# Placement and ordering of the decode step's new key columns in the NSA selected-key and window-key buffers within the attention loop

A Trainium2 kernel in raw Bass, reviewed for correctness before it was run.

## The reference

~~~python
import numpy as np
import jax, jax.numpy as jnp
from jax import lax
D_MODEL = 1024
BATCH = 1
SEQ = 512
DEPTH = 1
DEC_BATCH = 8
DEC_SEQ = 1
PAST_LEN = 256
PAGE_SIZE = 128
HEAD_DIM = 64
H_FOX = 8
H_NSA = 8
H_KV = 2
GQA_GROUP = H_NSA // H_KV
W_FOX = H_FOX * HEAD_DIM
W_NSA = H_NSA * HEAD_DIM
W_KV = H_KV * HEAD_DIM
D_FF = 2816
CMP_STRIDE = 16
CMP_LEN = 32
CMP_RATIO = CMP_LEN // CMP_STRIDE
CMP_HIDDEN = HEAD_DIM
SLC_LEN = 64
SLC_TOPN = 16
WINDOW = 512
ROPE_THETA = 10000.0
Q_BLOCK = 128
EPS = 1e-6
NEG = -1e30
FORCE_SCORE = 1e4
N_PAGES = PAST_LEN // PAGE_SIZE
N_POOL = (5 * DEC_BATCH * N_PAGES + 3) // 4
WIN_BUF = min(WINDOW, PAST_LEN)
IN_SPLITS = (W_FOX, W_FOX, W_FOX, H_FOX, W_NSA, 6 * W_KV, 3 * H_NSA)
IN_COLS = W_FOX * 3 + H_FOX + W_NSA + 6 * W_KV + 3 * H_NSA
kernel_name = 'hymba_fox_nsa_macaron_decode_step'
def rmsnorm(x, g):
    xf = x.astype(jnp.float32)
    y = xf * lax.rsqrt(jnp.mean(xf * xf, axis=-1, keepdims=True) + EPS)
    return (y * g.astype(jnp.float32)).astype(x.dtype)
def swiglu(x, wg, wu, wd):
    return (jax.nn.silu(x @ wg) * (x @ wu)) @ wd
def half_ffn(x, g_pre, wg, wu, wd, g_post):
    return x + 0.5 * rmsnorm(swiglu(rmsnorm(x, g_pre), wg, wu, wd), g_post)
def rope(x, pos):
    half = HEAD_DIM // 2
    inv = ROPE_THETA ** (-jnp.arange(half, dtype=jnp.float32) / half)
    ang = pos.astype(jnp.float32)[:, None] * inv[None, :]
    cos = jnp.cos(ang)[None, :, None, :]
    sin = jnp.sin(ang)[None, :, None, :]
    xf = x.astype(jnp.float32)
    x1, x2 = xf[..., :half], xf[..., half:]
    return jnp.concatenate([x1 * cos - x2 * sin, x2 * cos + x1 * sin], axis=-1).astype(x.dtype)
def blocked_over_queries(fn, *xs):
    n_q = xs[0].shape[1]
    qb = min(Q_BLOCK, n_q)
    nb = -(-n_q // qb)
    pad = nb * qb - n_q
    def split(x):
        x = jnp.pad(x, [(0, 0), (0, pad)] + [(0, 0)] * (x.ndim - 2), mode='edge')
        x = x.reshape(x.shape[0], nb, qb, *x.shape[2:])
        return jnp.moveaxis(x, 1, 0)
    out = lax.map(lambda a: fn(*a), tuple(split(x) for x in xs))
    out = jnp.moveaxis(out, 0, 1)
    out = out.reshape(out.shape[0], nb * qb, *out.shape[3:])
    return out[:, :n_q]
def project(n, w_in, b_f, pos):
    B, T = n.shape[:2]
    cuts, acc = [], 0
    for s in IN_SPLITS[:-1]:
        acc += s
        cuts.append(acc)
    parts = jnp.split(n @ w_in, cuts, axis=-1)
    fq = parts[0].reshape(B, T, H_FOX, HEAD_DIM)
    fk = parts[1].reshape(B, T, H_FOX, HEAD_DIM)
    fv = parts[2].reshape(B, T, H_FOX, HEAD_DIM)
    logf = jax.nn.log_sigmoid(parts[3].astype(jnp.float32) + b_f.astype(jnp.float32))
    nq = rope(parts[4].reshape(B, T, H_NSA, HEAD_DIM), pos)
    kvraw = parts[5].reshape(B, T, 3, 2, H_KV, HEAD_DIM)
    ks = rope(kvraw[:, :, :, 0].reshape(B, T, 3 * H_KV, HEAD_DIM), pos).reshape(B, T, 3, H_KV, HEAD_DIM)
    nkv = jnp.stack([ks, kvraw[:, :, :, 1]], axis=3).reshape(B, T, 6, H_KV, HEAD_DIM)
    ng = jax.nn.sigmoid(parts[6].reshape(B, T, H_NSA, 3))
    return fq, fk, fv, logf, nq, nkv, ng
def fox_attention(q, k, v, cum, qpos):
    L = k.shape[1]
    kpos = jnp.arange(L, dtype=jnp.int32)
    cum_t = jnp.swapaxes(cum, 1, 2)
    scale = HEAD_DIM ** -0.5
    def blk(qb_, pb):
        p = pb[0]
        s = jnp.einsum('bqhd,bkhd->bhqk', qb_, k, preferred_element_type=jnp.float32) * scale
        s = s + jnp.take(cum_t, p, axis=2)[..., None] - cum_t[:, :, None, :]
        s = jnp.where(kpos[None, None, None, :] <= p[None, None, :, None], s, NEG)
        a = jax.nn.softmax(s, axis=-1).astype(v.dtype)
        return jnp.einsum('bhqk,bkhd->bqhd', a, v)
    return blocked_over_queries(blk, q, qpos[None, :])
def compress(x, w1, w2, pe):
    B, L = x.shape[:2]
    n_ch = L // CMP_STRIDE
    n_cmp = n_ch - CMP_RATIO + 1
    seg = CMP_STRIDE * HEAD_DIM
    ch = x[:, :n_ch * CMP_STRIDE].reshape(B, n_ch, CMP_STRIDE, H_KV, HEAD_DIM)
    ch = jnp.swapaxes(ch, 2, 3).reshape(B, n_ch, H_KV, seg)
    hid = pe.reshape(-1) @ w1
    for r in range(CMP_RATIO):
        hid = hid + ch[:, r:r + n_cmp] @ w1[r * seg:(r + 1) * seg]
    return jax.nn.gelu(hid) @ w2
def nsa_attention(q, g, kv, kw, pw0, qpos, wk1, wk2, pek, wv1, wv2, pev):
    B, L = kv.shape[:2]
    dtype = kv.dtype
    scale = HEAD_DIM ** -0.5
    kc = compress(kv[:, :, 0], wk1, wk2, pek)
    vc = compress(kv[:, :, 1], wv1, wv2, pev)
    n_cmp = kc.shape[1]
    cmp_start_np = np.arange(n_cmp) * CMP_STRIDE
    cmp_end_np = cmp_start_np + CMP_LEN - 1
    n_slc = -(-L // SLC_LEN)
    slc_start_np = np.arange(n_slc) * SLC_LEN
    overlap = jnp.asarray(((cmp_start_np[None, :] <= (slc_start_np + SLC_LEN - 1)[:, None])
                           & (cmp_end_np[None, :] >= slc_start_np[:, None])).astype(np.float32))
    cmp_end = jnp.asarray(cmp_end_np.astype(np.int32))
    slc_start = jnp.asarray(slc_start_np.astype(np.int32))
    pad = n_slc * SLC_LEN - L
    def to_blocks(x):
        x = jnp.pad(x, ((0, 0), (0, pad), (0, 0), (0, 0)))
        return x.reshape(B, n_slc, SLC_LEN, H_KV, HEAD_DIM).transpose(0, 3, 1, 2, 4)
    kb = to_blocks(kv[:, :, 2])
    vb = to_blocks(kv[:, :, 3])
    n_sel = min(SLC_TOPN, n_slc)
    Lw = kw.shape[1]
    gather = jax.vmap(jax.vmap(lambda blocks, ids: blocks[ids]))
    blk_ids = jnp.arange(n_slc, dtype=jnp.int32)
    in_blk = jnp.arange(SLC_LEN, dtype=jnp.int32)
    def blk(qb_, gb, pb):
        p = pb[0]
        nq = p.shape[0]
        qg = qb_.reshape(B, nq, H_KV, GQA_GROUP, HEAD_DIM)
        s = jnp.einsum('bqhgd,bnhd->bhgqn', qg, kc, preferred_element_type=jnp.float32) * scale
        ok = cmp_end[None, :] <= p[:, None]
        a_cmp = jnp.where(ok, jax.nn.softmax(jnp.where(ok, s, NEG), axis=-1), 0.0)
        o_cmp = jnp.einsum('bhgqn,bnhd->bqhgd', a_cmp.astype(dtype), vc)
        imp = jnp.einsum('bhgqn,jn->bhqj', a_cmp, overlap)
        qblk = p // SLC_LEN
        forced = (blk_ids[None, :] == 0) | (blk_ids[None, :] == qblk[:, None]) | (blk_ids[None, :] == qblk[:, None] - 1)
        valid = slc_start[None, :] <= p[:, None]
        score = jnp.where(valid, jnp.where(forced, FORCE_SCORE, imp), -1.0)
        _, idx = lax.top_k(score, n_sel)
        ksel = gather(kb, idx)
        vsel = gather(vb, idx)
        tpos = idx[..., None] * SLC_LEN + in_blk
        s = jnp.einsum('bqhgd,bhqnld->bhgqnl', qg, ksel, preferred_element_type=jnp.float32) * scale
        s = jnp.where((tpos <= p[:, None, None])[:, :, None], s, NEG)
        a = jax.nn.softmax(s.reshape(B, H_KV, GQA_GROUP, nq, n_sel * SLC_LEN), axis=-1)
        a = a.reshape(B, H_KV, GQA_GROUP, nq, n_sel, SLC_LEN).astype(dtype)
        o_slc = jnp.einsum('bhgqnl,bhqnld->bqhgd', a, vsel)
        sw = min(Lw, WINDOW - 1 + nq)
        start = jnp.clip(p[0] - (WINDOW - 1) - pw0, 0, Lw - sw)
        kwin = lax.dynamic_slice_in_dim(kw, start, sw, axis=1)
        wpos = pw0 + start + jnp.arange(sw, dtype=jnp.int32)
        s = jnp.einsum('bqhgd,bkhd->bhgqk', qg, kwin[:, :, 0], preferred_element_type=jnp.float32) * scale
        dist = p[:, None] - wpos[None, :]
        s = jnp.where((dist >= 0) & (dist < WINDOW), s, NEG)
        a = jax.nn.softmax(s, axis=-1).astype(dtype)
        o_win = jnp.einsum('bhgqk,bkhd->bqhgd', a, kwin[:, :, 1])
        o = jnp.stack([o_cmp, o_slc, o_win], axis=-1).reshape(B, nq, H_NSA, HEAD_DIM, 3)
        return jnp.einsum('bqhdc,bqhc->bqhd', o, gb.astype(o.dtype))
    return blocked_over_queries(blk, q, g, qpos[None, :])
def merge_groups(o_fox, o_nsa, g_fox, g_nsa, w_out):
    B, T = o_fox.shape[:2]
    of = rmsnorm(o_fox.reshape(B, T, W_FOX), g_fox)
    on = rmsnorm(o_nsa.reshape(B, T, W_NSA), g_nsa)
    return jnp.concatenate([of, on], axis=-1) @ w_out
def setup_inputs(seed: int = 0) -> dict:
    key = jax.random.key(seed)
    ks = iter(jax.random.split(key, 40))
    f32 = jnp.float32
    def nrm(shape, scale):
        return scale * jax.random.normal(next(ks), shape, f32)
    def gain(n):
        return 1.0 + nrm((DEPTH, n), 0.05)
    return {
        'x_prompt': nrm((BATCH, SEQ, D_MODEL), 1.0),
        'x_sample': nrm((DEC_BATCH, DEC_SEQ, D_MODEL), 1.0),
        'cache_fox_kv': nrm((DEPTH, N_POOL, PAGE_SIZE, 2, H_FOX, HEAD_DIM), 1.0),
        'cache_fox_logf': jax.nn.log_sigmoid(2.0 + nrm((DEPTH, N_POOL, PAGE_SIZE, H_FOX), 1.0)),
        'cache_nsa_kv': nrm((DEPTH, N_POOL, PAGE_SIZE, 4, H_KV, HEAD_DIM), 1.0),
        'state_nsa_win_kv': nrm((DEPTH, DEC_BATCH, WIN_BUF, 2, H_KV, HEAD_DIM), 1.0),
        'page_table': jax.random.permutation(next(ks), N_POOL)[:DEC_BATCH * N_PAGES].reshape(DEC_BATCH, N_PAGES).astype(jnp.int32),
        'g_ffn1_pre': gain(D_MODEL),
        'w_ffn1_gate': nrm((DEPTH, D_MODEL, D_FF), D_MODEL ** -0.5),
        'w_ffn1_up': nrm((DEPTH, D_MODEL, D_FF), D_MODEL ** -0.5),
        'w_ffn1_down': nrm((DEPTH, D_FF, D_MODEL), D_FF ** -0.5),
        'g_ffn1_post': gain(D_MODEL),
        'g_mix_pre': gain(D_MODEL),
        'w_in': nrm((DEPTH, D_MODEL, IN_COLS), D_MODEL ** -0.5),
        'b_fox_f': 2.0 + nrm((DEPTH, H_FOX), 0.1),
        'w_cmpk_1': nrm((DEPTH, CMP_LEN * HEAD_DIM, CMP_HIDDEN), (CMP_LEN * HEAD_DIM) ** -0.5),
        'w_cmpk_2': nrm((DEPTH, CMP_HIDDEN, HEAD_DIM), CMP_HIDDEN ** -0.5),
        'pe_cmpk': nrm((DEPTH, CMP_LEN, HEAD_DIM), 0.1),
        'w_cmpv_1': nrm((DEPTH, CMP_LEN * HEAD_DIM, CMP_HIDDEN), (CMP_LEN * HEAD_DIM) ** -0.5),
        'w_cmpv_2': nrm((DEPTH, CMP_HIDDEN, HEAD_DIM), CMP_HIDDEN ** -0.5),
        'pe_cmpv': nrm((DEPTH, CMP_LEN, HEAD_DIM), 0.1),
        'g_fox_out': gain(W_FOX),
        'g_nsa_out': gain(W_NSA),
        'w_out': nrm((DEPTH, W_FOX + W_NSA, D_MODEL), (W_FOX + W_NSA) ** -0.5),
        'g_mix_post': gain(D_MODEL),
        'g_ffn2_pre': gain(D_MODEL),
        'w_ffn2_gate': nrm((DEPTH, D_MODEL, D_FF), D_MODEL ** -0.5),
        'w_ffn2_up': nrm((DEPTH, D_MODEL, D_FF), D_MODEL ** -0.5),
        'w_ffn2_down': nrm((DEPTH, D_FF, D_MODEL), D_FF ** -0.5),
        'g_ffn2_post': gain(D_MODEL),
    }
def reference(x_prompt, x_sample, cache_fox_kv, cache_fox_logf, cache_nsa_kv, state_nsa_win_kv, page_table,
              g_ffn1_pre, w_ffn1_gate, w_ffn1_up, w_ffn1_down, g_ffn1_post, g_mix_pre, w_in, b_fox_f,
              w_cmpk_1, w_cmpk_2, pe_cmpk, w_cmpv_1, w_cmpv_2, pe_cmpv, g_fox_out, g_nsa_out, w_out,
              g_mix_post, g_ffn2_pre, w_ffn2_gate, w_ffn2_up, w_ffn2_down, g_ffn2_post):
    f32 = jnp.float32
    pos_p = jnp.arange(SEQ, dtype=jnp.int32)
    pos_s = PAST_LEN + jnp.arange(DEC_SEQ, dtype=jnp.int32)
    win_p_keep = min(WINDOW, SEQ)
    win_s_keep = min(WINDOW, PAST_LEN + DEC_SEQ)
    yp, ys = x_prompt, x_sample
    fkv_p, flf_p, nkv_p, win_p = [], [], [], []
    fkv_s, flf_s, nkv_s, win_s = [], [], [], []
    for l in range(DEPTH):
        ffn1 = (g_ffn1_pre[l], w_ffn1_gate[l], w_ffn1_up[l], w_ffn1_down[l], g_ffn1_post[l])
        ffn2 = (g_ffn2_pre[l], w_ffn2_gate[l], w_ffn2_up[l], w_ffn2_down[l], g_ffn2_post[l])
        cmp_w = (w_cmpk_1[l], w_cmpk_2[l], pe_cmpk[l], w_cmpv_1[l], w_cmpv_2[l], pe_cmpv[l])
        hp = half_ffn(yp, *ffn1)
        fq, fk, fv, logf, nq, nkv, ng = project(rmsnorm(hp, g_mix_pre[l]), w_in[l], b_fox_f[l], pos_p)
        o_fox = fox_attention(fq, fk, fv, jnp.cumsum(logf, axis=1), pos_p)
        o_nsa = nsa_attention(nq, ng, nkv[:, :, :4], nkv[:, :, 4:], 0, pos_p, *cmp_w)
        hp = hp + rmsnorm(merge_groups(o_fox, o_nsa, g_fox_out[l], g_nsa_out[l], w_out[l]), g_mix_post[l])
        yp = half_ffn(hp, *ffn2)
        fkv_p.append(jnp.stack([fk, fv], axis=2))
        flf_p.append(logf)
        nkv_p.append(nkv[:, :, :4])
        win_p.append(nkv[:, SEQ - win_p_keep:, 4:])
        hs = half_ffn(ys, *ffn1)
        fq, fk, fv, logf, nq, nkv, ng = project(rmsnorm(hs, g_mix_pre[l]), w_in[l], b_fox_f[l], pos_s)
        past_fkv = cache_fox_kv[l][page_table].reshape(DEC_BATCH, PAST_LEN, 2, H_FOX, HEAD_DIM)
        past_lf = cache_fox_logf[l][page_table].reshape(DEC_BATCH, PAST_LEN, H_FOX)
        k_all = jnp.concatenate([past_fkv[:, :, 0], fk], axis=1)
        v_all = jnp.concatenate([past_fkv[:, :, 1], fv], axis=1)
        cum = jnp.cumsum(jnp.concatenate([past_lf.astype(f32), logf], axis=1), axis=1)
        o_fox = fox_attention(fq, k_all, v_all, cum, pos_s)
        past_nkv = cache_nsa_kv[l][page_table].reshape(DEC_BATCH, PAST_LEN, 4, H_KV, HEAD_DIM)
        kv_all = jnp.concatenate([past_nkv, nkv[:, :, :4]], axis=1)
        kw_all = jnp.concatenate([state_nsa_win_kv[l], nkv[:, :, 4:]], axis=1)
        o_nsa = nsa_attention(nq, ng, kv_all, kw_all, PAST_LEN - state_nsa_win_kv.shape[2], pos_s, *cmp_w)
        hs = hs + rmsnorm(merge_groups(o_fox, o_nsa, g_fox_out[l], g_nsa_out[l], w_out[l]), g_mix_post[l])
        ys = half_ffn(hs, *ffn2)
        fkv_s.append(jnp.stack([fk, fv], axis=2))
        flf_s.append(logf)
        nkv_s.append(nkv[:, :, :4])
        win_s.append(kw_all[:, kw_all.shape[1] - win_s_keep:])
    new_fox_kv_prompt = jnp.stack(fkv_p, axis=0)
    new_fox_logf_prompt = jnp.stack(flf_p, axis=0)
    new_nsa_kv_prompt = jnp.stack(nkv_p, axis=0)
    new_win_kv_prompt = jnp.stack(win_p, axis=0)
    new_fox_kv_sample = jnp.stack(fkv_s, axis=0)
    new_fox_logf_sample = jnp.stack(flf_s, axis=0)
    new_nsa_kv_sample = jnp.stack(nkv_s, axis=0)
    new_win_kv_sample = jnp.stack(win_s, axis=0)
    return (yp, ys, new_fox_kv_prompt, new_fox_logf_prompt, new_nsa_kv_prompt, new_win_kv_prompt,
            new_fox_kv_sample, new_fox_logf_sample, new_nsa_kv_sample, new_win_kv_sample)
_drawn_inputs = setup_inputs
def setup_inputs(seed=0):
    import zlib
    import numpy as np
    out = dict(_drawn_inputs(seed))
    spreads = {}
    factors = {'pe_cmpk': 6.755, 'g_ffn2_post': 3.722}
    for name, (base, spread) in spreads.items():
        noise = np.random.default_rng([zlib.crc32(name.encode()), seed]).standard_normal(out[name].shape)
        drawn = base * np.exp(spread * noise) if base else spread * noise
        out[name] = __import__('jax').numpy.asarray(drawn.astype(out[name].dtype))
    for name, factor in factors.items():
        out[name] = (out[name] * factor).astype(out[name].dtype)
    return out
~~~

## The kernel before

This version failed with a data race:

~~~text
RaceCondition: Single-core race (core 0)
WRITE(KD_154) without proper synchronization with prior op READ(TR_89) that updates t_stored1 to 48, but this WRITE only waited on t_stored1 >= 32. The prior op is SDMA packets on HWDGE queue of Activation (qActDynamicHW) engines 0,1,2,3,4,5,6,7,8,9,10,11,12,13,14,15 (#13 on engine 0).
Prior Instruction I-1938 : ACT DMACopy wait:S[projected]>=22 out=[dt.float32@out_nsa_set+199680:[[520, 128], [1, 520]]] in=[dt.float32@TR_89_set+520:[[2080, 128], [1, 520]]] queue=qActDynamicHW mode=Copy oob_is_err=True cce_op=AluOpType.bypass single_packet=False ant_dge_precooked=True  update:S[t_stored1]+=16
Current Instruction I-4017 : DVE TensorCopy out=[dt.float32@KD_154_set+256:[[2056, 128], [257, 8]]] in=[dt.float32@nk_new_61_set:[[16, 128], [1, 8]]] 
~~~

Parts that the change does not touch are left out, as marked.

~~~python
from contextlib import ExitStack
import numpy as np
import concourse.bass as bass
from concourse import mybir
F32 = mybir.dt.float32
F32R = mybir.dt.float32r
BF16 = mybir.dt.bfloat16
I32 = mybir.dt.int32
ALU = mybir.AluOpType
ACT = mybir.ActivationFunctionType
AX = mybir.AxisListType
P = 128
D_MODEL, SEQ, DEC, PAST, PAGE = 1024, 512, 8, 256, 128
TOK = SEQ + DEC
HALF = TOK // 2
DH, HF, HN, HKV = 64, 8, 8, 2
D_FF = 2816
CMP_STRIDE, CMP_LEN = 16, 32
THETA, EPS, NEG = 10000.0, 1e-6, -1e30
KT = D_MODEL // P
FT = D_FF // P
QT = SEQ // P
SCALE = DH ** -0.5
GROUPS = (12, 10)
NPG = PAST // PAGE
NPAGE = DEC * NPG
N_POOL = (5 * NPAGE + 3) // 4
NEWK = PAST + 1
N_CMP = (SEQ - CMP_LEN) // CMP_STRIDE + 1
N_CMP_S = (PAST - CMP_LEN) // CMP_STRIDE + 1
XLEN = SEQ + DEC * PAST + CMP_LEN
N_WIN = (XLEN - CMP_LEN) // CMP_STRIDE + 1
KCMP = NEWK + N_CMP_S
ROWS = DEC * HF
WARM = (34, 28, 20)
HSQ_PE, HSS_AT = 4, 2
DVE_SCALES = 2
KF_ORDER = (0, 4, 1, 5, 2, 6, 3, 7)
AT_HIDDEN, AT_CMP_KV, AT_CMP_SCORES, AT_CMP_BACK = 13, 15, 17, 25
AT_PICK, AT_FOX_KEYS, AT_NSA_KEYS, AT_TURN, AT_VALUES, AT_DECODED = 18, 22, 26, 30, 33, 36
GUESTS = (AT_HIDDEN, AT_CMP_KV, AT_CMP_SCORES, AT_CMP_BACK, AT_PICK, AT_FOX_KEYS, AT_NSA_KEYS, AT_TURN, AT_VALUES,
          AT_DECODED)
TILES = (["fg"] + ["fq"] * 4 + ["fk"] * 4 + ["fv"] * 4
         + ["nq"] * 4 + ["cmpk", "slck", "wink", "cmpv", "slcv", "winv"])
NPROJ = len(TILES)
ROPED = ("nq", "cmpk", "slck", "wink")
AUXED = ROPED + ("fg", "fv", "slcv", "winv")
STACKED = ("fq", "nq", "fk", "slck", "wink")
STORED = {5 + n: ("fox", n) for n in range(8)}
STORED.update({17: ("nsa", 0), 20: ("nsa", 1), 18: ("nsa", 2), 21: ("nsa", 3), 19: ("win", 0), 22: ("win", 1)})
CONSTS = [("ident", P), ("ones", P), ("rot", P), ("cos", TOK), ("sin", TOK), ("cmask", P), ("cok", P),
          ("pick", 4 * ROWS), ("is_h", HF), ("is_b", DEC), ("is_kv", HKV), ("eps", 2),
          ("causal", P), ("sel", HF * P)]
GAINS = ["ffn1_pre", "ffn1_post", "mix_pre", "out", "mix_post", "ffn2_pre", "ffn2_post"]
FFN_ITEMS = 2 * FT + 2 * 2 * KT
IT_PROJ = FFN_ITEMS
IT_OUT = IT_PROJ + NPROJ
IT_F2 = IT_OUT + KT
N_ITEMS = IT_F2 + FFN_ITEMS
FFN_STEPS = FFN_ITEMS // 2
# ... lines 61 to 89 left out
PAIRS = 48
PT_SLOTS = 6
PR_SLOTS = 8
# ... lines 93 to 117 left out
def layer_kernel(nc, I, O):
    with ExitStack() as ctx:
        made = {}
        def sem(name):
            if name not in made:
                made[name] = ctx.enter_context(nc.semaphore(name))
# ... lines 124 to 135 left out
        ctx.enter_context(nc.sbuf_tensor("reserved", [P, room // 4], F32))
# ... lines 137 to 149 left out
        C = fixed.put("consts", [P, kept], F32)
# ... lines 151 to 164 left out
        fg_new = fixed.put("fg_new", [P, DEC], F32)
        pages = fixed.put("pages", [1, NPAGE], I32)
        dense = Region(fixed.end, 3 * KT * tile_b + 8 * 4096)
        H = dense.put("H", [P, KT, TOK], F32)
        xh0 = dense.at
        XH = dense.put("XH", [P, KT, TOK], F32R)
        xl0 = dense.at
        XL = dense.put("XL", [P, KT, TOK], F32R)
        w_at = dense.at
        RAW = dense.put("RAW", [P, 2, 2, KT * P], F32)
        WH = dense.put("WH", [P, 2, KT * P], F32R)
        WL = dense.put("WL", [P, 2, KT * P], F32R)
        a0, asize = dense.end, base + room - dense.end
        ffn = Region(a0, asize)
        UH = ffn.put("UH", [P, GROUPS[0], TOK], F32R)
        UL = ffn.put("UL", [P, GROUPS[0], TOK], F32R)
        Y = ffn.put("Y", [P, KT, TOK], F32)
        GT = ffn.put("GT", [P, 2, TOK], F32)
        UT = ffn.put("UT", [P, 2, TOK], F32)
        ST = ffn.put("ST", [P, 2, TOK], F32)
        HT = ffn.put("HT", [P, 2, TOK], F32)
        SQ = ffn.put("SQ", [P, 2, TOK], F32)
        ACC = ffn.put("ACC", [P, TOK], F32)
        att = Region(a0, asize)
        OT = att.put("OT", [P, 8, TOK], F32)
        QXN = att.put("QXN", [P, 4, SEQ], F32)
        KXN = att.put("KXN", [P, 4, SEQ], F32)
        VTN = att.put("VTN", [P, QT, 2 * P], F32)
        f0 = att.at
        QXF = att.put("QXF", [P, 4, SEQ], F32)
        KXF = att.put("KXF", [P, 4, SEQ], F32)
        VTF = att.put("VTF", [P, QT, 4 * P], F32)
        att.at = f0 + 24640
        p0 = att.at
        PTS = att.put("PTS", [P, PT_SLOTS, QT, P], F32)
        t0 = att.at
        TR = att.put("TR", [P, 4, TOK], F32)
        r0 = att.at
        PR = [att.put("PRB", [P, 4, SEQ], F32)]
# ... lines 204 to 207 left out
        HID = [att.put("HIDK", [P, N_WIN], F32), att.put("HIDV", [P, N_WIN], F32)]
        W2 = att.put("W2", [P, 2, P], F32)
        KC = att.put("KC", [P, HKV, 32], F32)
        kc_new = att.put("kc_new", [P, P], F32)
        vc_new = att.put("vc_new", [P, P], F32)
        VCZ = att.put("VCZ", [P, 4, P], F32)
# ... lines 214 to 216 left out
        QBN = att.put("QBN", [P, DEC * 32], F32)
        LFS = att.put("LFS", [ROWS, NEWK], F32)
        CUMS = att.put("CUMS", [ROWS, NEWK], F32)
        rope = Region(r0, 4 * tile_b)
        RO = rope.put("RO", [P, 2, TOK], F32)
        RC = rope.put("RC", [P, TOK], F32)
        RS = rope.put("RS", [P, TOK], F32)
        fgr = Region(p0, 12288)
        LF = [fgr.put(f"LF{i}", [P, TOK], F32) for i in range(5)]
# ... lines 226 to 229 left out
        X = [at("XK", [P, HKV, XLEN], xh0), at("XV", [P, HKV, XLEN], xh0 + 2 * XLEN * 4)]
        W1 = [at(name, [P, CMP_LEN // 2, DH], xh0 + 4 * XLEN * 4 + 4096 * n) for n, name in enumerate(("W1K", "W1V"))]
        VF = [at("VF0", [P, 8, 512], xh0), at("VF1", [P, 8, 512], xh0 + 16384)]
        SCM = at("SCM", [P, QT, HN, 32], xh0)
        kf_b = -(-16 * NEWK // 32) * 32
        kf0 = xh0 + 66048 - 5 * kf_b
        KF = [at(f"KF{n}", [P, 4, NEWK], kf0 + kf_b * n if n < 5 else xh0 + 32768 + kf_b * (n - 5))
              for n in range(DEC)]
        VW = at("VW", [P, NPAGE, P], xh0 + 32768)
        dead = Region(kf0, 5 * kf_b)
        SC = [dead.put("SF", [ROWS, NEWK], F32), dead.put("SN", [ROWS, KCMP], F32),
              dead.put("SW", [ROWS, NEWK], F32)]
        PZ = [dead.put(name, [P, NPG, DEC * 32], F32) for name in ("PZF", "PZS", "PZW")]
        EF = dead.put("EF", [ROWS, 2, HF, DH], F32)
        EN = dead.put("EN", [ROWS, 2, HKV, DH], F32)
        OS = dead.put("OS", [ROWS, 2, DH], F32)
        PN = dead.put("PN", [ROWS, 3, DEC], F32)
        PNT = dead.put("PNT", [DEC, 3, ROWS], F32)
        PCX = dead.put("PCX", [ROWS, DEC, 16], F32)
        PCZ = dead.put("PCZ", [P, ROWS], F32)
# ... lines 250 to 252 left out
        GB = att.put("GB", [ROWS, 4, DEC], F32)
        picked = att.put("picked", [ROWS, 4], F32)
        QBF = at("QBF", [P, 4, DEC * 32], f0)
        PCT = at("PCT", [P, 2, SEQ], f0 + 4096)
        KW = at("KW", [P, DEC, NEWK], f0 + 8192)
        VS = at("VS", [P, NPAGE, P], f0 + 8192 + 4 * DEC * NEWK)
        KD = at("KD", [P, DEC, NEWK], t0)
        on = Region(t0, 4 * tile_b)
        OR = on.put("OR", [P, 2, TOK], F32)
        OACC = on.put("OACC", [P, 2, TOK], F32)
        osq = Region(r0, 4 * tile_b)
        OSQ = osq.put("OSQ", [P, 3, TOK], F32)
        ps = ctx.enter_context(nc.psum_tensor("ps", [P, 8, 512], F32))
# ... lines 266 to 288 left out
        D_F = (0, len(dmas) - FFN_STEPS)
        IT_F = (0, IT_F2)
        def item_width(k):
            if IT_PROJ <= k < IT_F2:
                return KT * P
            M = (k if k < IT_PROJ else k - IT_F2) // 2
# ... lines 295 to 337 left out
        POST = {"a": "ffn1_post", "b": "mix_post", "c": "ffn2_post"}
        def score_bank(v):
            return v % 4
        def scale_p(eng, tensor_scalar, u):
            fox, h, br, i, _ = unit(u)
            W = P * (i + 1)
# ... lines 344 to 361 left out
        def _(sp):
# ... lines 363 to 408 left out
            sp.wait_ge(sem("pages_in"), 16)
            page = [sp.value_load(pages[0:1, n:n + 1], min_val=0, max_val=N_POOL - 1) for n in range(NPAGE)]
            sp.wait_ge(used, IT_OUT)
            sp.wait_ge(w_hi, IT_OUT)
            sp.wait_ge(w_lo, IT_OUT)
            for n in (0, 1):
# ... lines 415 to 418 left out
                for half in range(2):
                    part = slice(64 * half, 64 * half + 64)
                    for g in range(NPAGE):
                        c = SEQ + g * PAGE - half
                        sp.dma_start(X[n][part, :, c:c + PAGE],
# ... lines 424 to 434 left out
            sp.dma_start(W2[:, :, :], I["w2"]).then_inc(sem("w2_in"), 16)
            for g in range(NPAGE):
                b, h = g // NPG, g % NPG
                sp.dma_start(LFS[HF * b:HF * b + HF, h * PAGE:(h + 1) * PAGE],
# ... lines 439 to 450 left out
            for name in sorted({stored_sem(j) for j in STORED}):
                sp.wait_ge(sem(name), max(stored_count(j) for j in STORED if stored_sem(j) == name))
            for g in range(NPAGE):
                b, h = g // NPG, g % NPG
                sp.dma_start(KD[:, b, h * PAGE:(h + 1) * PAGE],
                             I["nsa_t"][bass.ds(page[g], 1), :, 2, :].rearrange("a p n -> p (a n)")
                             ).then_inc(sem("kd_in"), 16)
            sp.wait_ge(sem("att_pv"), 16)
            sp.dma_start(KW[:, :, 0:PAST], I["win_k"]).then_inc(sem("kw_in"), 16)
            for g in range(NPAGE):
                sp.dma_start(VS[:, g, :],
                             I["nsa_v"][bass.ds(page[g], 1)].rearrange("a p n -> p (a n)")
                             ).then_inc(sem("vs_in"), 16)
            sp.wait_ge(sem("cmp_back"), 2)
            for g in range(NPAGE):
                sp.dma_start(VF[g // 8][:, g % 8, :],
                             I["fox_v"][bass.ds(page[g], 1)].rearrange("a p n -> p (a n)")
# ... lines 468 to 477 left out
        def _(act):
# ... lines 479 to 626 left out
            def exponentials(m):
                act.wait_ge(sem("att_max"), m + 1)
                for v in (2 * m, 2 * m + 1):
                    W = P * (unit(v)[3] + 1)
# ... lines 631 to 638 left out
            def guest(m):
# ... lines 640 to 648 left out
                elif m == AT_CMP_BACK:
                    act.wait_ge(sem("cmp_back"), 1)
                    nc.scalar.copy(PCT[:, 0, :], ps[:, 4, :]).then_inc(sem("cmp_pct0"), 1)
                elif m == AT_NSA_KEYS:
                    act.wait_ge(sem("d_scored"), 1)
                    nc.scalar.copy(SC[1][:, :], ps[0:ROWS, 4, 0:KCMP]).then_inc(sem("sn_out"), 1)
# ... lines 655 to 662 left out
            def follow(m):
# ... lines 664 to 672 left out
                elif m == AT_FOX_KEYS + 1:
                    act.wait_ge(sem("d_max"), 1)
                    decode_exp(0, 0, 0, NEWK)
                elif m == AT_NSA_KEYS + 1:
                    act.wait_ge(sem("d_max"), 2)
                    decode_exp(1, 1, 0, NEWK)
# ... lines 679 to 731 left out
        def _(dve):
# ... lines 733 to 847 left out
                    link(nc.vector.tensor_copy(cum_hi[r, :], LF[1][r, 0:SEQ]))
                    dve.wait_ge(sem("new_cleared"), 1)
                    nc.vector.tensor_copy(cumb[0:HF, :], LF[1][r, 0:SEQ])
                elif step == 2:
                    link(nc.vector.tensor_tensor(LF[2][r, 0:SEQ], LF[1][r, 0:SEQ], cum_hi[r, :], ALU.subtract))
                    link(nc.vector.tensor_copy(cumb[r, :], LF[2][r, 0:SEQ]))
                else:
                    link(nc.vector.tensor_tensor(LF[3][r, 0:SEQ], LF[2][r, 0:SEQ], cumb[r, :], ALU.subtract))
                    nc.vector.tensor_copy(cumb[64:64 + HF, :], LF[3][r, 0:SEQ]).then_inc(sem("cum_ready"), 1)
            def cast_constants():
                dve.wait_ge(sem("late_in"), 16)
                nc.vector.tensor_copy(identb[:, :], ident)
                nc.vector.tensor_copy(causalb[:, :], late[:, 0:P])
                nc.vector.tensor_copy(selb[:, :], late[:, P:P + HF * P]).then_inc(sem("bf_ready"), 1)
            def project():
                for j in range(NPROJ + 1):
                    if j < NPROJ:
                        dve.wait_ge(used, IT_PROJ + j + 1)
                        if j >= 4:
                            old = j - 4
                            if old in STORED and TILES[old] not in ROPED:
                                dve.wait_ge(sem(stored_sem(old)), stored_count(old))
                            if TILES[old] in STACKED and TILES[old] not in ROPED:
                                dve.wait_ge(sem("stack_hi"), of_kind(old, STACKED) + 1)
                            if TILES[old] in AUXED:
                                dve.wait_ge(sem("turned"), of_kind(old, AUXED) + 1)
                            if TILES[old] == "fg":
                                dve.wait_ge(sem("turned_out"), 1)
                        nc.vector.tensor_tensor(two(TR[:, j % 4, :]), halves(j % 2), two(R1[:, :]),
                                                ALU.mult).then_inc(sem("projected"), 1)
                    if j > 0 and TILES[j - 1] in ROPED:
                        rope_part(j - 1)
                    if j < NPROJ - 2:
                        split(IT_PROJ + j + 2)
                    if j < NPROJ:
                        dve.wait_ge(sem("projected"), j + 1)
                        if TILES[j] not in ROPED:
                            stacks(j)
                        if j == 1:
                            forget_arguments()
                        elif j == 2:
                            forget_gates()
                        elif 3 <= j < 7:
                            forget_sums(j - 3)
                        elif j == 7:
                            cast_constants()
                    if j > 0 and TILES[j - 1] in ROPED:
                        stacks(j - 1)
            def largest(m):
                v, W = 2 * m, P * (unit(2 * m)[3] + 1)
                dve.wait_ge(sem("att_scored"), v + 2)
                nc.vector.reduce_max(row_max[:, v:v + 2], ps[:, score_bank(v):score_bank(v) + 2, 0:W], AX.X,
                                     negate=True).then_inc(sem("att_max"), 1)
            def divide(m):
                u = 2 * m
                dve.wait_ge(sem("att_exp"), u + 2)
                nc.vector.reciprocal(row_inv[:, u:u + 2], row_sum[:, u:u + 2]).then_inc(sem("att_inv"), 1)
                if unit(u)[3] >= DVE_SCALES:
                    scale_p(dve, nc.vector.tensor_scalar, u)
                    scale_p(dve, nc.vector.tensor_scalar, u + 1)
            def by_row(t):
                return view(t[:, :, :], 0, [[HN, QT], [1, HN], [0, 32]])
            def guest(m):
                if m == AT_HIDDEN:
                    dve.wait_ge(sem("cmp_hid"), 1)
                    nc.vector.tensor_copy(HID[1][:, :], ps[:, 5, 0:N_WIN]).then_inc(sem("hid_v_out"), 1)
                elif m == AT_CMP_KV:
                    dve.wait_ge(sem("cmp_kv"), 2)
                    dve.wait_ge(sem("vc_cleared"), 1)
                    for h in range(HN):
                        nc.vector.tensor_copy(VCZ[32 * (h % 4):32 * (h % 4) + 32, h // 2,
                                                  64 * (h % 2):64 * (h % 2) + 64],
                                              ps[0:32, 5, 64 * (h // 4):64 * (h // 4) + 64])
                    nc.vector.tensor_copy(vc_new[:, :], ps[:, 5, P:2 * P]).then_inc(sem("vc_out"), 1)
                elif m == AT_CMP_SCORES:
                    dve.wait_ge(sem("cmp_scored"), 1)
                    for odd in (0, 1):
                        q = nc.vector.tensor_tensor(view(SCM[:, :, :, :], 32 * odd, [[256, QT], [64, 4], [1, 32]]),
                                                    view(ps[:, 4 + odd, :], 0, [[128, QT], [32, 4], [1, 32]]),
                                                    view(const("cmask"), 0, [[32, QT], [0, 4], [1, 32]]), ALU.add)
                    link(q, "cmp_rows_out")
                elif m == AT_PICK:
                    dve.wait_ge(sem("d_picked"), 1)
                    link(nc.vector.tensor_tensor(GB[:, :, :], view(ps[0:ROWS, 4, :], 0, [[DEC, 4], [1, DEC]]),
                                                 view(const("is_b")[0:ROWS, :], 0, [[0, 4], [1, DEC]]), ALU.mult),
                         "gb_out")
                elif m == AT_FOX_KEYS:
                    dve.wait_ge(sem("kf_scored"), 1)
                    link(nc.vector.tensor_tensor(SC[0][:, :], ps[0:ROWS, 4, 0:NEWK], CUMS[:, :], ALU.subtract))
                    link(nc.vector.tensor_tensor(SC[0][:, :], SC[0][:, :], ps[ROWS:P, 4, 0:NEWK], ALU.add), "sf_out")
                elif m == AT_CMP_BACK:
                    dve.wait_ge(sem("cmp_back"), 2)
                    nc.vector.tensor_copy(PCT[:, 1, :], ps[:, 5, :]).then_inc(sem("cmp_pct1"), 1)
                elif m == AT_NSA_KEYS:
                    dve.wait_ge(sem("d_scored"), 2)
                    link(nc.vector.tensor_copy(SC[2][:, :], ps[0:ROWS, 5, 0:NEWK]), "sw_out")
                elif m == AT_TURN:
                    dve.wait_ge(sem("d_new_turned"), 1)
                    nc.vector.tensor_copy(PNT[:, :, :], ps[0:DEC, 5, 0:3 * ROWS].rearrange("p (n r) -> p n r", n=3))
                    nc.vector.tensor_copy(PCZ[:, :], ps[:, 5, 3 * ROWS:4 * ROWS]).then_inc(sem("d_pnt"), 1)
                elif m == AT_VALUES:
                    dve.wait_ge(sem("d_pv"), 1)
                    for a in (0, 1):
                        part = slice(ROWS * a, ROWS * a + ROWS)
                        q = nc.vector.tensor_tensor(EF[:, a, :, :], view(ps[part, 4, :], 0, [[DH, HF], [1, DH]]),
                                                    view(const("is_h")[part, :], 0, [[1, HF], [0, DH]]), ALU.mult)
                    dve.wait_ge(sem("d_pv"), 2)
                    for a in (0, 1):
                        part = slice(ROWS * a, ROWS * a + ROWS)
                        q = nc.vector.tensor_tensor(EN[:, a, :, :], view(ps[part, 5, :], 0, [[DH, HKV], [1, DH]]),
                                                    view(const("is_kv")[part, :], 0, [[1, HKV], [0, DH]]), ALU.mult)
                    link(q, "e_out")
                elif m == AT_DECODED:
                    dve.wait_ge(sem("d_ot"), 2)
                    for g in (0, 1):
                        for j in (0, 1):
                            q = nc.vector.tensor_copy(
                                OT[64 * j:64 * j + 64, 4 * g:4 * g + 4, SEQ:TOK],
                                view(ps[0:DH, 4, :], g * ROWS + j, [[2, 4], [HF, DEC]]))
                    q.then_inc(sem("o_all"), 1)
            def follow(m):
                if m == AT_CMP_SCORES:
                    nc.vector.reduce_max(cmax[:, :, :], SCM[:, :, :, :], AX.X).then_inc(sem("cmp_max"), 1)
                elif m == AT_PICK:
                    link(nc.vector.reduce_sum(picked[:, :], GB[:, :, :], AX.X))
                    dve.wait_ge(sem("lf_in"), 16 * NPAGE)
                    link(nc.vector.tensor_copy(LFS[:, PAST:NEWK], picked[:, 3:4]))
                    link(nc.vector.tensor_tensor_scan(CUMS[:, :], view(ones[0:ROWS, :], 0, [[0, NEWK]]), LFS[:, :],
                                                      0.0, ALU.mult, ALU.add))
                elif m == AT_PICK + 1:
                    dve.wait_ge(sem("qb_cleared"), 1)
                    for h in range(HF):
                        part = slice(64 * (h % 2), 64 * (h % 2) + 64)
                        kv = slice(64 * (h // 4), 64 * (h // 4) + 64)
                        nc.vector.tensor_copy(view(QBF[part, h // 2, :], h, [[128, 2], [40, 4]]),
                                              view(fq_new[part, h // 2, :], 0, [[4, 2], [1, 4]]))
                        q = nc.vector.tensor_copy(view(QBN[kv, :], h, [[128, 2], [40, 4]]),
                                                  view(nq_new[part, h // 2, :], 0, [[4, 2], [1, 4]]))
                    q.then_inc(sem("qb_filled"), 1)
                    for n in range(DEC):
                        q = nc.vector.tensor_copy(KF[n][:, :, PAST], fk_new[:, :, KF_ORDER[n]])
                    q.then_inc(sem("kf_new"), 1)
                elif m == AT_CMP_SCORES + 3:
                    dve.wait_ge(sem("cmp_exp"), 1)
                    link(nc.vector.reduce_sum(csum[:, :, :], SCM[:, :, :, :], AX.X))
                    link(nc.vector.reciprocal(csum[:, :, :], csum[:, :, :]))
                    nc.vector.tensor_tensor(cinv[:, :, :], view(gates[:, :, :], 0, [[24, QT], [3, HN]]),
                                            csum[:, :, :], ALU.mult).then_inc(sem("cmp_inv"), 1)
                elif m == AT_FOX_KEYS:
                    nc.vector.reduce_max(dmax[:, 0:1], SC[0][:, :], AX.X, negate=True).then_inc(sem("d_max"), 1)
                elif m == AT_FOX_KEYS + 2:
                    dve.wait_ge(sem("d_exp"), 1)
                    link(nc.vector.reciprocal(dinv[:, 0:1], dsum[:, 0:1]))
                    nc.vector.tensor_scalar(SC[0][:, :], SC[0][:, :], dinv[:, 0:1], None, ALU.mult).then_inc(
                        sem("d_p"), 1)
                    nc.vector.tensor_copy(KD[:, :, PAST], nk_new[:, 0, :])
                    nc.vector.tensor_copy(KW[:, :, PAST], nk_new[:, 1, :]).then_inc(sem("kdw_new"), 1)
                elif m == AT_NSA_KEYS:
                    dve.wait_ge(sem("sn_out"), 1)
                    nc.vector.reduce_max(dmax[:, 1:2], SC[1][:, 0:NEWK], AX.X, negate=True)
                    nc.vector.reduce_max(dmax[:, 2:3], SC[2][:, :], AX.X, negate=True)
                    nc.vector.reduce_max(dmax[:, 3:4], SC[1][:, NEWK:KCMP], AX.X, negate=True).then_inc(sem("d_max"), 1)
                elif m == AT_NSA_KEYS + 2:
                    dve.wait_ge(sem("d_exp"), 4)
                    link(nc.vector.reciprocal(dinv[:, 1:4], dsum[:, 1:4]))
                    for n, (buf, a, b) in ((1, (1, 0, NEWK)), (2, (2, 0, NEWK)), (3, (1, NEWK, KCMP))):
                        q = nc.vector.tensor_scalar(SC[buf][:, a:b], SC[buf][:, a:b], dinv[:, n:n + 1],
                                                    picked[:, n % 3:n % 3 + 1], ALU.mult, op1=ALU.mult)
                    link(q, "d_p")
                elif m == AT_NSA_KEYS + 3:
                    for n in range(3):
                        nc.vector.tensor_scalar(PN[:, n, :], const("is_b")[0:ROWS, :], SC[n][:, PAST:NEWK], None,
                                                ALU.mult)
                    link(nc.vector.memset(PCX[:, :, :], 0.0))
                    nc.vector.tensor_tensor(PCX[:, :, 0:N_CMP_S],
                                            view(SC[1][:, NEWK:KCMP], 0, [[0, DEC], [1, N_CMP_S]]),
                                            view(const("is_b")[0:ROWS, :], 0, [[1, DEC], [0, N_CMP_S]]),
                                            ALU.mult).then_inc(sem("d_pn"), 1)
                elif m == AT_VALUES:
                    nc.vector.reduce_sum(OS[:, 0, :], view(EF[:, :, :, :], 0, [[1, DH], [DH, 2 * HF]]), AX.X)
                    nc.vector.reduce_sum(OS[:, 1, :], view(EN[:, :, :, :], 0, [[1, DH], [DH, 2 * HKV]]),
                                         AX.X).then_inc(sem("d_o"), 1)
            def attention():
                for m in range(PAIRS + 3):
                    if m < PAIRS:
                        largest(m)
                    if m >= 3 and m not in GUESTS:
                        turn_out(dve, nc.vector.tensor_copy, 2 * (m - 3), "att_even_out")
                    if 1 <= m <= PAIRS:
                        divide(m - 1)
                    if m in GUESTS:
                        guest(m)
                        turn_out(dve, nc.vector.tensor_copy, 2 * (m - 3), "att_even_out")
                    follow(m)
            project()
            dve.wait_ge(sem("lf_stored"), 16)
            dve.wait_ge(sem("lf_new"), 1)
            dve.wait_ge(sem("turned_out"), of_kind(NPROJ, ("fg", "fv", "slcv", "winv")))
            attention()
            split(IT_OUT)
            split(IT_OUT + 1)
            for g in (0, 1):
                for t in range(1, 4):
                    dve.wait_ge(sem("osq"), 4 * g + t + 1)
                    if g + t > 1:
                        dve.wait_ge(sem("oacc"), 3 * g + t - 1)
                    nc.vector.tensor_tensor(OACC[:, g, :], OACC[:, g, :], OSQ[:, t - 1, :], ALU.add).then_inc(
                        sem("oacc"), 1)
            for t in range(9):
                if t < 8:
                    dve.wait_ge(sem("orstd"), t // 4 + 1)
                    nc.vector.tensor_tensor(OT[:, t, :], OT[:, t, :], OR[:, t // 4, :], ALU.mult).then_inc(
                        sem("onormed"), 1)
                if t:
                    dve.wait_ge(sem("onormed"), t)
                    low("o", "out", t - 1)
            for t in range(KT):
                dve.wait_ge(used, IT_OUT + t + 1)
                nc.vector.tensor_copy(two(Y[:, t, :]), halves(t % 2)).then_inc(sem("ydone_b"), 1)
                split(IT_OUT + t + 2)
            after("b", "ffn2_pre")
            ffn(1, "c")
            after("c", None)
        @block.gpsimd
        def _(pool):
            nc.gpsimd.memset(fg_new[:, :], 0.0)
            nc.gpsimd.memset(cumb[:, :], 0.0).then_inc(sem("new_cleared"), 1)
            def accumulate(s, t, par, number):
                if number == KT - 1:
                    return
                pool.wait_ge(sem("ysq"), since("ysq", s, t + 1))
                if number == 0:
                    nc.gpsimd.tensor_copy(ACC[:, :], SQ[:, 0, :]).then_inc(sem("acc"), 1)
                    return
                pool.wait_ge(sem("acc"), since("acc", s, t))
                nc.gpsimd.tensor_tensor(ACC[:, :], ACC[:, :], SQ[:, par, :], ALU.add).then_inc(
                    sem("acc"), 1)
            def ffn(f, s):
                def body(st):
                    if st.kind == "gu":
                        pool.wait_ge(sem("hid_hi"), since("hid_hi", f, st.gate + 1))
                        nc.gpsimd.tensor_tensor(row(UL, st.m), HT[:, st.par, :], row(UH, st.m),
                                                ALU.subtract).then_inc(sem("hid_lo"), 1)
                    elif st.g == 1:
                        accumulate(s, st.m, st.par, st.number)
                run_ffn(pool, body)
            def project():
                for j in range(NPROJ):
                    if TILES[j] in ROPED:
                        r = of_kind(j, ROPED)
                        pool.wait_ge(sem("projected"), j + 1)
                        if r >= 1:
                            pool.wait_ge(sem("roped"), r)
                        nc.gpsimd.tensor_tensor(RC[:, :], TR[:, j % 4, :], cos, ALU.mult).then_inc(
                            sem("rope_cos"), 1)
            def by_row(t):
                return view(t[:, :, :], 0, [[HN, QT], [1, HN], [0, 32]])
            def follow(m):
                if m == AT_CMP_SCORES:
                    pool.wait_ge(sem("cmp_max"), 1)
                    nc.gpsimd.tensor_tensor(SCM[:, :, :, :], SCM[:, :, :, :], by_row(cmax), ALU.subtract).then_inc(
                        sem("cmp_shift"), 1)
                    pool.wait_ge(sem("att_scored"), 4 * HF)
                    nc.gpsimd.memset(QBF[:, :, :], 0.0).then_inc(sem("qb_cleared"), 1)
                elif m == AT_CMP_SCORES + 4:
                    pool.wait_ge(sem("cmp_inv"), 1)
                    nc.gpsimd.tensor_tensor(SCM[:, :, :, :], SCM[:, :, :, :], by_row(cinv), ALU.mult).then_inc(
                        sem("cmp_scaled"), 1)
                    pool.wait_ge(sem("cmp_scaled"), 1)
                    nc.gpsimd.tensor_tensor(SCM[:, :, :, :], SCM[:, :, :, :],
                                            view(const("cok"), 0, [[32, QT], [0, HN], [1, 32]]), ALU.mult).then_inc(
                        sem("cmp_p"), 1)
                elif m == AT_CMP_SCORES + 8:
                    pool.wait_ge(sem("kf_scored"), 1)
                    for n in range(3):
                        q = nc.gpsimd.memset(PZ[n][:, :, :], 0.0)
                    q.then_inc(sem("pz_cleared"), 1)
            def attention():
                for m in range(PAIRS):
                    for u in (2 * m, 2 * m + 1):
                        if unit(u)[3] < DVE_SCALES:
                            scale_p(pool, nc.gpsimd.tensor_scalar, u)
                    follow(m)
            ffn(0, "a")
            project()
            nc.gpsimd.memset(QBN[:, :], 0.0)
            nc.gpsimd.memset(VCZ[:, :, :], 0.0).then_inc(sem("vc_cleared"), 1)
            attention()
            for t in range(KT):
                accumulate("b", t, t % 2, t)
            ffn(1, "c")
        @block.tensor
        def _(pe):
            def ready(k):
                pe.wait_ge(w_hi, k + 1)
                pe.wait_ge(w_lo, k + 1)
            def products(par, n, xh, xl, slot, first=True, last=True, kt0=0, arrived=None):
                for kt in range(n):
                    if arrived:
                        arrived(kt)
                    cols = slice(kt * P, kt * P + P)
                    for p, (w, x) in enumerate(((WH, xh), (WH, xl), (WL, xh))):
                        for half in (0, 1):
                            q = nc.tensor.matmul(ps[:, 2 * slot + half, 0:HALF], w[:, par, cols],
                                                 x[:, kt0 + kt, half * HALF:(half + 1) * HALF],
                                                 start=first and kt == 0 and p == 0,
                                                 stop=last and kt == n - 1 and p == 2)
                q.then_inc(used, 1)
            def all_partitions(src, slot, start=True, stop=True):
                for half in (0, 1):
                    q = nc.tensor.matmul(ps[:, 2 * slot + half, 0:HALF], ones,
                                         src[:, half * HALF:(half + 1) * HALF], start=start, stop=stop)
# ... lines 1160 to 1248 left out
            def scores(v):
                fox, _, br, i, _ = unit(v)
                W = P * (i + 1)
# ... lines 1252 to 1301 left out
            def hidden_windows():
                for n in (0, 1):
                    pe.wait_ge(sem(f"cmp_in{n}"), 16 * (2 + 2 * NPAGE + 2 + 2))
                    for j in range(CMP_LEN // 2):
                        for kv in range(HKV):
# ... lines 1307 to 1348 left out
            def fox_keys():
                pe.wait_ge(sem("qb_filled"), 1)
                pe.wait_ge(sem("kf_new"), 1)
                pe.wait_ge(sem("kf_in"), 16 * NPAGE)
                for m in range(DEC // 2):
                    for t in range(4):
# ... lines 1355 to 1361 left out
            def nsa_keys_of_decode():
                pe.wait_ge(sem("kdw_new"), 1)
                pe.wait_ge(sem("kd_in"), 16 * NPAGE)
                for b in KF_ORDER:
                    nc.tensor.matmul(ps[rows_of(b), 4, 0:NEWK], only(QBN, b), KD[:, b, :],
# ... lines 1367 to 1370 left out
                q.then_inc(sem("d_scored"), 1)
                pe.wait_ge(sem("kw_in"), 16)
                for b in KF_ORDER:
                    q = nc.tensor.matmul(ps[rows_of(b), 5, 0:NEWK], only(QBN, b), KW[:, b, :],
# ... lines 1375 to 1393 left out
            def decode_values():
                pe.wait_ge(sem("vf_in"), 16 * NPAGE)
                for b in KF_ORDER:
                    for h in range(NPG):
# ... lines 1398 to 1401 left out
                nc.tensor.matmul(ps[0:ROWS, 4, :], PNT[:, 0, :], v_new[:, 0:512], start=False,
                                 stop=True, skip_group_check=True).then_inc(sem("d_pv"), 1)
                pe.wait_ge(sem("vs_in"), 16 * NPAGE)
                pe.wait_ge(sem("vw_in"), 16)
                for h in range(NPG):
# ... lines 1407 to 1425 left out
            def guest(m):
# ... lines 1427 to 1437 left out
                elif m == AT_FOX_KEYS:
                    fox_keys()
                elif m == AT_NSA_KEYS:
                    nsa_keys_of_decode()
                elif m == AT_TURN:
# ... lines 1443 to 1481 left out
def positions():
    inv = (np.float32(THETA) ** (-np.arange(DH // 2, dtype=np.float32) / np.float32(DH // 2))).astype(np.float32)
    pos = np.concatenate([np.arange(SEQ), np.full(DEC, PAST)]).astype(np.float32)
    ang = np.tile(inv, P // (DH // 2))[:, None] * pos[None, :]
# ... lines 1486 to 1490 left out
def constants():
# ... lines 1492 to 1506 left out
    values = {
# ... lines 1508 to 1511 left out
        "eps": np.tile([EPS, 4 * EPS], (P, 1)),
# ... lines 1513 to 1516 left out
def lay_out(x):
# ... lines 1518 to 1559 left out
    out["w1"], out["w2"], out["pe"] = w1, w2, pe
    out["pages"] = get("page_table").reshape(1, NPAGE)
    fkv = get("cache_fox_kv")[0]
    out["fox_k"] = fkv[:, :, 0].reshape(N_POOL, PAGE, 4, P).transpose(0, 3, 2, 1)
# ... lines 1564 to 1569 left out
    out["win_k"] = state[:, :, 0].transpose(2, 0, 1)
    out["win_v"] = state[:, :, 1].reshape(NPAGE, PAGE, P).transpose(1, 0, 2)
    out["win_old"] = state.reshape(DEC * PAST, 2 * P)
    return {n: np.ascontiguousarray(a) for n, a in out.items()}
OUTPUTS = {"y": (P, KT, TOK), "fox": (8, P, TOK), "logf": (HF, TOK), "nsa": (4, P, TOK), "win": (2, P, TOK),
           "win_old": (DEC * PAST, 2 * P)}
def kernel(**inputs):
# ... lines 1577 to 1580 left out
    I = {n: nc.dram_tensor(f"in_{n}", a.shape, mybir.dt.from_np(a.dtype), kind="ExternalInput").ap()
         for n, a in arrays.items()}
    O = {n: nc.dram_tensor(f"out_{n}", s, F32, kind="ExternalOutput").ap() for n, s in OUTPUTS.items()}
# ... lines 1584 to 1601 left out
~~~

## The change

The decode token's own key has to go into column `PAST` of `KD` (selected keys) and `KW` (window keys), which are laid over memory freed by the projection and by the fox attention. The copies move one turn later, to `AT_NSA_KEYS - 1`. Each now follows a wait for the page loads of its own buffer (`kd_in`, `kw_in`). The SP queue issues those loads only after the old contents are stored or consumed, so the vector engine inherits that order, and `kdw_new` still releases the tensor engine for the scores of turn `AT_NSA_KEYS`.

~~~diff
--- before.py
+++ after.py
@@ -999,9 +999,12 @@
                     dve.wait_ge(sem("d_exp"), 1)
                     link(nc.vector.reciprocal(dinv[:, 0:1], dsum[:, 0:1]))
                     nc.vector.tensor_scalar(SC[0][:, :], SC[0][:, :], dinv[:, 0:1], None, ALU.mult).then_inc(
                         sem("d_p"), 1)
+                elif m == AT_NSA_KEYS - 1:
+                    dve.wait_ge(sem("kd_in"), 16 * NPAGE)
                     nc.vector.tensor_copy(KD[:, :, PAST], nk_new[:, 0, :])
+                    dve.wait_ge(sem("kw_in"), 16)
                     nc.vector.tensor_copy(KW[:, :, PAST], nk_new[:, 1, :]).then_inc(sem("kdw_new"), 1)
                 elif m == AT_NSA_KEYS:
                     dve.wait_ge(sem("sn_out"), 1)
                     nc.vector.reduce_max(dmax[:, 1:2], SC[1][:, 0:NEWK], AX.X, negate=True)
~~~

## The check

The check is the build for the chip, then a run in the instruction-level simulator with its race detector on. The run must end, and the outputs must be finite and agree with the reference within bounds. The ways it can end:

A. it passes
B. a data race: two accesses to the same memory (SBUF, PSUM or DRAM) that nothing orders, a PSUM bank conflict among them
C. a semaphore race: a wait that different increments can meet, or an increment or clear that is not ordered with a wait and can change what the wait sees
D. deadlock or hang: instructions wait on each other for ever, whether the build finds the cycle, the simulator stops, or the run times out
E. NaN or inf turns up in an output or on the way
F. wrong values: finite, but they differ from the reference by more than the check allows
G. a read of memory that was never written or still holds another tile's data, or an access out of bounds
H. the build refuses the kernel: no space, an operand or instruction that the hardware rules do not allow, or a check of the builder such as low-precision accumulation
I. the chip stops the program with an error

## The review, before the run

**KD over TR (the reported race).** `KD` starts at `t0` and takes 8·257·4 = 8224 bytes, inside the 8320 bytes of `TR`. Column 256 falls at elements 256, 513, 770, …, 2055, two in each `TR` slot, so stores from several slots matter.
- SP runs `for name in sorted({stored_sem(j) for j in STORED})` with the maximum count before it issues any `KD` page.
- Each page adds 16 to `kd_in`, and NPAGE is 16. The new `dve.wait_ge(sem("kd_in"), 16 * NPAGE)` waits for 256, the full total, so no partial completion can meet it.
- All pages landed implies SP passed every stored wait, so the store that takes `t_stored1` to 48 is ordered before the copy, along with the stores of the other slots.

**Other readers of TR.** DVE waits for the final `turned_out` before `attention()`, which covers the PE transposes of slcv and winv. Fox stacks were awaited in `project()`. The rope reads precede DVE's own rope step. Safe.

**KW over KXF and VTF.** `KW` takes f0+8192 to f0+16416, all of `KXF` and the first 32 bytes of `VTF`. SP waits for `att_pv` 16 before the load. Fox has 32 units, 16 pairs, so 16 covers them if the count is per pair; the increment is not shown. DVE now waits for `kw_in` 16, one DMA. `VS` begins where `KW` ends and finishes at f0+24608, below f0+24640.

**Branch selection.** `AT_NSA_KEYS - 1` is 25, also `AT_CMP_BACK`, but that name is handled in `guest`. The DVE `follow` branches are 17, 18, 19, 20, 22, 24, 25, 26, 28, 29 and 33, so nothing is shadowed. Turn 25 runs once and `kdw_new` rises once.

**Deadlock.**
- DVE at turn 25 now depends on SP. The shown SP waits before `kw_in` are `pages_in`, projection work, the stores and `att_pv` 16; `cmp_back` 2 comes after `KW` and `VS` in SP order.
- The fox keys are needed by turn 22. The elided SP lines appear to hold that load and its waits.
- PV of pair 15 should come well before turn 25.
- PE waits for `kdw_new` in `guest(26)`. DVE reaches `follow(25)` after its copy of bank 5 and `turn_out(44)`, which need PE work of turn 25 or earlier.
- The existing `d_pn` (DVE turn 29, apparently for PE turn 30) has the same one-turn distance. No cycle is visible.

**Visibility to PE.** `kdw_new` sits on the second copy only. Both copies are on the in-order vector queue, and the `KF` columns at turn 19 use the same pattern. PE still waits for `kd_in` and `kw_in` itself.

**Later reuse.** `OACC` and `OR` lie on `KD`. ACT waits for `d_scored`, which follows PE's wait for `kdw_new`, so the column write is ordered before them. `VF` replaces `SCM` only after `cmp_back` 2.

**Shapes and numerics.** The copies are the same [128, 8] fp32 moves. Page DMAs write columns 0 to 255 and the copy writes column 256, so every byte PE reads is written and none is written twice. `d_p` stays on its tensor_scalar and its count is unchanged.

**Least trust.** The old run stopped at the `KD` write, so turns 25 onward were not exercised by it. One soft spot is `link(q, "d_p")` at turn 28: `d_p` already stands at 1 from turn 24. If `link` counts only its own calls, its wait would be met early and the `PN` reads of `SC` at turn 29 would lack an order. The definition is not shown. The elided ordering around banks 4 and 5 and the weight reload over `dead` is equally unseen.

The reported race is closed for all slots, and no new cycle or overlap appears. What remains is mostly the chance of another race further on.

A 0.64, B 0.18, C 0.03, D 0.06, E 0.01, F 0.05, G 0.01, H 0.01, I 0.01

Forecast: A.

## The result

The version failed with a data race.

~~~text
RaceCondition: Single-core race (core 0)
READ(SN_133) without proper synchronization with prior op WRITE(SN_133) which is DVE instruction #440, but this READ is only synchronized with DVE instructions through #439.
Prior Instruction I-4069 : DVE TensorScalarPtr wait:S[dve_chain]>=16 out=[dt.float32@SN_133_set:[[272, 64], [1, 257]]] in=[dt.float32@SN_133_set:[[272, 64], [1, 257]], dt.float32@dinv_147_set+1:[[4, 64], [1, 1]], dt.float32@picked_149_set+1:[[4, 64], [1, 1]]] op0=AluOpType.mult reverse0=False op1=AluOpType.mult reverse1=False apply_transpose=False is_tensor_scalar_addr=False is_scalar_tensor_tensor=False is_tensor_tensor_scan=False negate_second_output=False 
Current Instruction I-4081 : DVE TensorScalarPtr out=[dt.float32@PN_141_set+8:[[24, 64], [1, 8]]] in=[dt.float32@consts_49_set+1944:[[1956, 64], [1, 8]], dt.float32@SN_133_set+256:[[272, 64], [1, 1]]] op0=AluOpType.mult reverse0=False op1=AluOpType.bypass reverse1=False apply_transpose=False is_tensor_scalar_addr=False is_scalar_tensor_tensor=False is_tensor_tensor_scan=False negate_second_output=False 
~~~

## The repair

A later version passed the same check. Against the failing version:

~~~diff
--- before.py
+++ after.py
@@ -992,20 +992,19 @@
                     link(nc.vector.reduce_sum(csum[:, :, :], SCM[:, :, :, :], AX.X))
                     link(nc.vector.reciprocal(csum[:, :, :], csum[:, :, :]))
                     nc.vector.tensor_tensor(cinv[:, :, :], view(gates[:, :, :], 0, [[24, QT], [3, HN]]),
                                             csum[:, :, :], ALU.mult).then_inc(sem("cmp_inv"), 1)
                 elif m == AT_FOX_KEYS:
                     nc.vector.reduce_max(dmax[:, 0:1], SC[0][:, :], AX.X, negate=True).then_inc(sem("d_max"), 1)
                 elif m == AT_FOX_KEYS + 2:
                     dve.wait_ge(sem("d_exp"), 1)
                     link(nc.vector.reciprocal(dinv[:, 0:1], dsum[:, 0:1]))
-                    nc.vector.tensor_scalar(SC[0][:, :], SC[0][:, :], dinv[:, 0:1], None, ALU.mult).then_inc(
-                        sem("d_p"), 1)
+                    link(nc.vector.tensor_scalar(SC[0][:, :], SC[0][:, :], dinv[:, 0:1], None, ALU.mult), "d_p")
                 elif m == AT_NSA_KEYS - 1:
                     dve.wait_ge(sem("kd_in"), 16 * NPAGE)
                     nc.vector.tensor_copy(KD[:, :, PAST], nk_new[:, 0, :])
                     dve.wait_ge(sem("kw_in"), 16)
                     nc.vector.tensor_copy(KW[:, :, PAST], nk_new[:, 1, :]).then_inc(sem("kdw_new"), 1)
                 elif m == AT_NSA_KEYS:
                     dve.wait_ge(sem("sn_out"), 1)
                     nc.vector.reduce_max(dmax[:, 1:2], SC[1][:, 0:NEWK], AX.X, negate=True)
                     nc.vector.reduce_max(dmax[:, 2:3], SC[2][:, :], AX.X, negate=True)
~~~

## Why

**The lines.** At `AT_NSA_KEYS + 2` (turn 28) the vector engine scales three ranges of `SC` in place and ends with `link(q, "d_p")`, where `q` is the third instruction. At `AT_NSA_KEYS + 3` (turn 29) the loop `for n in range(3)` reads `SC[n][:, PAST:NEWK]` as a per-partition scalar. That branch has no wait before those reads, so their order rests on the wait inside `link(q, "d_p")`.

`link` is called with no target value, so it must derive the value it waits for. Its definition is not printed. The evidence fits a helper that raises the named semaphore, counts its own calls for that name, and waits for that count.

`d_p`, however, is also raised outside `link`. At `AT_FOX_KEYS + 2` (turn 24) the code writes `.then_inc(sem("d_p"), 1)` directly on the `tensor_scalar`.

**The arithmetic.** Turn 24 leaves `d_p` at 1 and `link` has counted nothing. At turn 28 `link` makes its first call on `d_p` and waits for 1. That value already stands, so the wait returns at once. The value that marks the end of the three scalings is 2.

**The message.** The prior write I-4069 is the first of the three. Its operands `dinv_147_set+1`, `picked_149_set+1` and a row of 257 elements in `SN_133` match `n` = 1. It carries `wait:S[dve_chain]>=16`, which fits the linked `reciprocal` just before it. Order is therefore known through #439, presumably that reciprocal, and not for #440.

The reader I-4081 writes `PN_141_set+8` and reads `SN_133_set+256`. That is `n` = 1 of the `PN` loop, since `PN[:, 1, :]` begins 8 elements in and `PAST` is 256. The trip `n` = 0 drew no report: `SC[0]` was last written at turn 24, which `d_p` at 1 does cover.

The waits of turn 29 for other engines do not close the gap. `divide(28)` waits for exponentials that needed `largest(28)`, which DVE issued before #440.

**The place of the change.** The turn 24 increment and the turn 28 link stand in the version before the change as well. That run stopped earlier, at the `KD` write. With the `KD` and `KW` copies behind `kd_in` and `kw_in`, the run went on to this older fault.

**The repair.** One statement changes: the turn 24 scaling becomes `link(nc.vector.tensor_scalar(...), "d_p")`. Two effects follow: a wait right after that scaling, and one more counted call on `d_p`. The first cannot order #440, which comes four turns later. So the cure must be the second: the turn 28 call now waits for 2, which, in the code printed, only the increment on the third scaling supplies. The vector queue is in order, and the checker accepts that increment for all three writes.

This is a cure. The reads now follow a completion signal raised by the last of the producers. The total on `d_p` stays at 2, so other waits on it keep their meaning. The `KD` and `KW` lines are untouched by the repair and passed with it.

An explicit `dve.wait_ge(sem("d_p"), 2)` before the `PN` loop should serve as well (not run).

**Not settled.** The body of `link`, the exact value of its turn 28 wait, and the identity of #439 are inferred.

## On a chip

Harm is improbable here, though nothing shown rules it out. The Trainium skill's "VectorE: DVE Perf Modes" reports that a per-partition scalar produced by the immediately preceding vector instruction is read stale without a semaphore, and that one intervening vector instruction removed this. Here at least the other two scalings stand between write and read, but that measurement was not made on this kernel.

## The review in hindsight

The review described the fault and then chose another letter. It wrote: "If `link` counts only its own calls, its wait would be met early and the `PN` reads of `SC` at turn 29 would lack an order." That is case B with the right semaphore, turns and buffers, yet B received 0.18 and the forecast was A.

The earlier line "`d_p` stays on its tensor_scalar and its count is unchanged." is true of the change, but it speaks of the increments on `d_p` and not of who keeps the target of the wait. The step that went wrong was to leave the question of `link` open because its definition is not shown.

The body of `link` is left out, but most of its calls are printed. None passes a target, so the helper must find the value itself, most simply by counting its calls, and a bare `.then_inc` on a semaphore is a step such a count would miss. In the printed DVE code the other names given to `link` (`cmp_rows_out`, `gb_out`, `sf_out`, `sw_out`, `e_out`) are raised only through it; `d_p` alone is raised both ways. The turn 29 branch also has no wait of its own to make up for it. That was enough to put B first.

The review was right that the reported `KD` race was closed and that turns 25 onward had not been exercised by the old run. The later version passed with those copies unchanged.

## What to carry to other kernels

When a helper raises a semaphore and waits for a value it counts itself, list every increment of that semaphore. One raised outside the helper before its call leaves the helper's wait too low, and the wait can pass early. When a race report is fixed, read on past the point where the old run stopped, because faults behind it were never exercised. A vector instruction that reads what an earlier vector instruction wrote needs such a wait or an explicit drain too: the skill's VectorE page says the drain that follows every vector op by itself does not make a read after a write safe.
